# A change to a kernel

A Trainium2 kernel in Tile for eight cores. Each change is traced through the code before it is run; then its result is given, and at the end why.

## The inputs

From the reference program:

~~~python
D_MODEL = 1024
BATCH = 1
SEQ = 512
DEPTH = 2
HEAD_DIM = 64
ROPE_THETA = 10000.0
EPS = 1e-6
Q_BLOCK = 128
A_HEADS = 4
MOBA_BLOCK = 256
MOBA_TOPK = 3
B_HEADS = 8
B_KV_HEADS = 2
WINDOW = 128
C_HEADS = 4
C_HALF = HEAD_DIM // 2
N_BRANCH = 3
D_FF = 2816
CONV_W = 3
A_W = A_HEADS * HEAD_DIM
B_QW = B_HEADS * HEAD_DIM
B_KVW = B_KV_HEADS * HEAD_DIM
C_W = C_HEADS * HEAD_DIM
IN_SIZES = (A_W, A_W, A_W, B_QW, B_KVW, B_KVW, C_W, C_W, C_W, N_BRANCH * D_MODEL)
IN_COLS = sum(IN_SIZES)
SPLIT_POINTS = tuple(np.cumsum(IN_SIZES)[:-1].tolist())
kernel_name = "hybrid_moba_swa_diff_convglu"
_drawn_inputs = setup_float32
def setup_float32(seed: int = 0) -> dict:
    key = jax.random.key(0)
    ks = jax.random.split(key, 24)
    n = jax.random.normal
    f32 = jnp.float32
    def gain(k, shape):
        return 1.0 + 0.02 * n(k, shape, f32)
    return {
        "x": n(ks[0], (BATCH, SEQ, D_MODEL), f32),
        "attn_norm": gain(ks[1], (DEPTH, D_MODEL)),
        "w_in": n(ks[2], (DEPTH, D_MODEL, IN_COLS), f32) * D_MODEL ** -0.5,
        "qn_a": gain(ks[3], (DEPTH, HEAD_DIM)),
        "kn_a": gain(ks[4], (DEPTH, HEAD_DIM)),
        "qn_b": gain(ks[5], (DEPTH, HEAD_DIM)),
        "kn_b": gain(ks[6], (DEPTH, HEAD_DIM)),
        "sinks": 0.5 * n(ks[7], (DEPTH, B_HEADS), f32),
        "qn_c": gain(ks[8], (DEPTH, C_HALF)),
        "kn_c": gain(ks[9], (DEPTH, C_HALF)),
        "lam_q1": 0.1 * n(ks[10], (DEPTH, C_HALF), f32),
        "lam_k1": 0.1 * n(ks[11], (DEPTH, C_HALF), f32),
        "lam_q2": 0.1 * n(ks[12], (DEPTH, C_HALF), f32),
        "lam_k2": 0.1 * n(ks[13], (DEPTH, C_HALF), f32),
        "subln": gain(ks[14], (DEPTH, HEAD_DIM)),
        "w_pa": n(ks[15], (DEPTH, A_W, D_MODEL), f32) * A_W ** -0.5,
        "w_pb": n(ks[16], (DEPTH, B_QW, D_MODEL), f32) * B_QW ** -0.5,
        "w_pc": n(ks[17], (DEPTH, C_W, D_MODEL), f32) * C_W ** -0.5,
        "w_out": n(ks[18], (DEPTH, D_MODEL, D_MODEL), f32) * D_MODEL ** -0.5,
        "mlp_norm": gain(ks[19], (DEPTH, D_MODEL)),
        "w_up": n(ks[20], (DEPTH, D_MODEL, 2 * D_FF), f32) * D_MODEL ** -0.5,
        "conv_w": 0.5 * n(ks[21], (DEPTH, CONV_W, 2 * D_FF), f32),
        "conv_b": 0.01 * n(ks[22], (DEPTH, 2 * D_FF), f32),
        "w_down": n(ks[23], (DEPTH, D_FF, D_MODEL), f32) * D_FF ** -0.5,
    }
def setup_float32(seed=0):
    import zlib
    import numpy as np
    out = dict(_drawn_inputs(seed))
    spreads = {}
    factors = {'qn_a': 8.0,
     'kn_a': 8.0,
     'qn_b': 8.0,
     'kn_b': 8.0,
     'sinks': 200.0,
     'qn_c': 5.146,
     'kn_c': 4.636,
     'subln': 4.746,
     'mlp_norm': 3.711,
     'conv_b': 6.311}
    for name, (base, spread) in spreads.items():
        noise = np.random.default_rng([zlib.crc32(name.encode()), seed]).standard_normal(out[name].shape)
        drawn = base * np.exp(spread * noise) if base else spread * noise
        out[name] = __import__('jax').numpy.asarray(drawn.astype(out[name].dtype))
    for name, factor in factors.items():
        out[name] = (out[name] * factor).astype(out[name].dtype)
    return out
def setup_inputs():
    return {k: jnp.asarray(v).astype(jnp.bfloat16) for k, v in setup_float32(0).items()}
~~~

## The kernel

This version passes the check below. Parts that the changes do not touch are left out, as marked.

~~~python
import math
import concourse.bass as bass
import numpy as np
from concourse import mybir
ALU = mybir.AluOpType
AF = mybir.ActivationFunctionType
AX = mybir.AxisListType
BF = mybir.dt.bfloat16
F16 = mybir.dt.float16
F32 = mybir.dt.float32
I32 = mybir.dt.int32
D = 1024
S = 512
NL = 2
FF = 2816
FL = FF // 8
HS = S // 2
# ... lines 18 to 20 left out
MT = [(0, 128), (128, 128), (256, 96)]
QK = 384
# ... lines 23 to 61 left out
def kernel(tc, ins, outs):
    nc = tc.nc
    out = outs[0]
    V, A, T, G = nc.vector, nc.scalar, nc.tensor, nc.gpsimd
# ... lines 66 to 68 left out
    cmask_d = nc.inline_tensor(mask_np, name="cmask_tab")
    bmask_d = nc.inline_tensor(_band_mask(), name="bmask_tab")
    id_d = nc.inline_tensor(np.eye(128, dtype=np.float32), name="id_tab")
    with (
        tc.sbuf_pool(name="const", bufs=1) as cp,
        tc.sbuf_pool(name="wts", bufs=1) as wp,
# ... lines 75 to 83 stand in the diff
        nc.sync.dma_start(out=xin[:], in_=ins["x"][0].rearrange("(c p) d -> p c d", p=128))
        pid = nc.sync.partition_id()
        half = nc.sync.snap(pid // 2)
        quad = nc.sync.snap(pid // 4)
        id32 = cp.tile([128, 128], F32, name="id32")
        nc.scalar.dma_start(out=id32[:], in_=id_d[:, :])
# ... lines 90 to 95 stand in the diff
        def load_qkv(l):
            wi = w3(l)
            wq = wp.tile([128, 8, 576], BF, name="wq")
            B0, C0 = 768, 1536
            for dst, off in ((0, pid * 64 + B0), (128, quad * 64 + (B0 + 512)), (64, half * 64), (192, half * 64 + 256),
                             (256, half * 64 + C0), (320, half * 64 + (C0 + 256)), (384, quad * 64 + (B0 + 640)),
                             (448, half * 64 + 512), (512, half * 64 + (C0 + 512))):
                nc.sync.dma_start(out=wq[:, :, dst:dst + 64], in_=wi[:, :, bass.ds(off, 64)])
            W[l]["qkv"] = wq
        def load_gates(l, hold=None):
            wg = wp.tile([128, 8, 3, 128], BF, name="wg")
            if hold is not None:
                V.tensor_copy(wg[:, 0, :, 0], hold[:, 0:3])
            for b in range(3):
                nc.sync.dma_start(out=wg[:, :, b, :], in_=w3(l)[:, :, bass.ds(pid * 128 + (2304 + b * 1024), 128)])
            W[l]["g"] = wg
        def load_proj(l, hold=None):
            wpj = wp.tile([128, 8, 128], BF, name="wpj")
            if hold is not None:
                V.tensor_copy(wpj[:, 0:5:4, 0], hold[:, 0:2])
            nc.sync.dma_start(out=wpj[0:64, :, :], in_=ins["w_pb"][l].rearrange("(h p) c -> p h c", p=64))
            nc.sync.dma_start(out=wpj[64:128, 0:4, :], in_=ins["w_pa"][l].rearrange("(h p) c -> p h c", p=64))
            nc.sync.dma_start(out=wpj[64:128, 4:8, :], in_=ins["w_pc"][l].rearrange("(h p) c -> p h c", p=64))
            W[l]["p"] = wpj
        def load_out(l, hold=None):
            wo = wp.tile([128, 8, 128], BF, name="wo")
            if hold is not None:
# ... lines 123 to 129 stand in the diff
            for hh in range(2):
# ... lines 131 to 136 stand in the diff
            wui = ins["w_up"][l].rearrange("(k p) c -> p k c", p=128)
            nc.sync.dma_start(out=wu[:, :, 0:352], in_=wui[:, :, bass.ds(pid * FL, FL)])
            nc.sync.dma_start(out=wu[:, :, 352:704], in_=wui[:, :, bass.ds(pid * FL + FF, FL)])
            W[l]["u"] = wu
            wd = wp.tile([128, 3, 1024], BF, name="wd")
            if hold is not None:
                V.tensor_copy(wd[0:96, 1:3, 0], hold[0:96, 0:2])
            nc.sync.dma_start(out=wd[:, 0:2, :], in_=ins["w_down"][l, 0:256, :].rearrange("(m p) c -> p m c", p=128))
            nc.sync.dma_start(out=wd[0:96, 2, :], in_=ins["w_down"][l, 256:352, :])
            W[l]["d"] = wd
# ... lines 147 to 167 stand in the diff
        V.tensor_copy(idb[:], id32[:])
        ones32 = cp.tile([128, 128], F32, name="ones32")
        V.memset(ones32[:], 1.0)
        onesb = cp.tile([128, 128], BF, name="onesb")
        V.memset(onesb[:], 1.0)
        V.memset(amask[:, 0:256], 0.0)
        cq = cp.tile([128, 8], F32, name="cq")
        V.memset(cq[:, 0:4], 1.0 / 64)
# ... lines 176 to 192 stand in the diff
            V.tensor_scalar(gb[:, 0:128], pb[:, 0:128], 0.125, None, ALU.mult)
            V.tensor_copy(gb[:, 128:256], pb[:, 128:256])
            V.tensor_scalar(gb[:, 256:320], pb[:, 256:320], 32.0 ** -0.5, None, ALU.mult)
            V.tensor_copy(gb[:, 320:384], pb[:, 320:384])
            lamr = cp.tile([128, 128], F32, name="lamr")
            V.tensor_copy(lamr[:], pb[:, 384:512])
            pb2 = pmm.tile([128, 512], F32, name="mm")
# ... lines 200 to 209 left out
            V.tensor_reduce(ls[:, 0:2], lp[:].rearrange("p (a b) -> p a b", b=32), AX.X, ALU.add)
            A.activation(ls[:, 2:4], ls[:, 0:2], AF.Exp)
            nlam = cp.tile([128, 1], F32, name="nlam")
            V.tensor_scalar(nlam[:], ls[:, 3:4], ls[:, 2:3], -li, ALU.subtract, ALU.add)
            cos = cp.tile([128, 4, QK], F32, name="cos")
            sin = cp.tile([128, 4, QK], F32, name="sin")
# ... lines 216 to 233 stand in the diff
            SUB.append(sub)
            SINK.append(sink)
            NLAM.append(nlam)
# ... lines 237 to 253 stand in the diff
            V.tensor_scalar(y.bitcast(I32), v.bitcast(I32), -0.5, 1597463007.0, ALU.mult, ALU.add)
            t = kp.tile([128, 16], F32, name=f"nt_{tag}")
            for _ in range(iters):
                V.tensor_tensor(t[:, 0:n], y, y, ALU.mult)
                V.scalar_tensor_tensor(t[:, 0:n], t[:, 0:n], -0.5, v, ALU.mult, ALU.mult)
                V.scalar_tensor_tensor(y, t[:, 0:n], 1.5, y, ALU.add, ALU.mult)
        slots = {}
        shared = []
        for l in range(NL):
            for hf in range(2):
                for nm, shp, dt in (("x1", [128, 8, HS], F16), ("s1", [128, 8, 2], F32), ("y", [128, 8, HS], F16),
                                    ("m", [128, 8, HS], F16), ("x2", [128, 8, HS], F16), ("s2", [128, 8, 2], F32),
                                    ("r", [128, 8, HS], F16)):
                    if l == 0:
                        t = sp.tile(shp, dt, name=f"{nm}_{hf}")
                        shared.append(t[:])
                    else:
                        t = slots[nm, 0, hf]
                    slots[nm, l, hf] = t
        for hf in range(2):
            t = sp.tile([128, 2, 1024], BF, name=f"of_{hf}")
# ... lines 275 to 281 stand in the diff
            t = cp.tile([128, HS], F32, name=f"xa{hf}")
            V.tensor_copy(t[:], xps[:, 2 * hf:2 * hf + 2, :].rearrange("p c d -> p (c d)"))
            xres.append(t)
        with tc.collective(replica_groups=CORES, shared_outs=shared, sems=30) as cc:
            sem_it = iter(cc.sems)
            def gather(key, src, ns=2500, **pat):
                dst = slots[key]
                sem = next(sem_it)
                if not pat:
# ... lines 291 to 298 stand in the diff
                xg = kp.tile([128, HS], F16, name="xg")
                V.tensor_scalar(xg[:], xr[:], gn[:, gi:gi + 1], None, ALU.mult)
                wx = gather((f"x{which}", l, hf), xg[:], ns=None)
                sq = kp.tile([128, HS], BF, name="sqx")
                A.activation(sq[:], xr[:], AF.Square)
                ps = pmm.tile([128, 512], F32, name="mm")
                for c in range(2):
                    T.matmul(ps[:, c:c + 1], sq[:, c * 128:(c + 1) * 128], onesb[:, 0:1], start=True, stop=True)
                st = kp.tile([128, 2], F32, name="stx")
                V.tensor_copy(st[:], ps[:, 0:2])
# ... lines 309 to 325 stand in the diff
                rb = cp.tile([128, HS], F32, name=f"rb{which}{hf}")
# ... lines 327 to 334 stand in the diff
                    QT[l] = dp2.tile([128, 4, 384], F16, name="qt")
                    QS[l] = dp2.tile([128, 3, 4, 64], F16, name="qs")
# ... lines 337 to 364 stand in the diff
                    for o, e in ((0, 32), (256, 16)):
                        n = 8 * e
                        src = qk[:, o:o + n].rearrange("p (g h e) -> p g h e", h=2, e=e)
                        dst = a2[:, o:o + n].rearrange("p (g h e) -> p g h e", h=2, e=e)
                        sn = SIN[l][:, c, o:o + n].rearrange("p (g h e) -> p g h e", h=2, e=e)
                        for h in range(2):
# ... lines 371 to 383 stand in the diff
                    V.tensor_tensor(nt[:, 0:384].rearrange("p (g e) -> p g e", e=192)[:, :, 0:64],
                                    a1[:, 0:128].rearrange("p (g e) -> p g e", e=64),
                                    rq[:, 0:2].unsqueeze(2).to_broadcast([128, 2, 64]), ALU.mult)
                    V.tensor_tensor(nt[:, 512:640].rearrange("p (g e) -> p g e", e=64),
                                    a1[:, 128:256].rearrange("p (g e) -> p g e", e=64),
                                    rq[:, 2:4].unsqueeze(2).to_broadcast([128, 2, 64]), ALU.mult)
                    V.tensor_tensor(nt[:, 256:576].rearrange("p (g e) -> p g e", e=160)[:, :, 0:32],
                                    a1[:, 256:320].rearrange("p (g e) -> p g e", e=32),
                                    rq[:, 4:6].unsqueeze(2).to_broadcast([128, 2, 32]), ALU.mult)
# ... lines 393 to 406 stand in the diff
                den = kp.tile([128, 8], F32, name="den")
# ... lines 408 to 414 stand in the diff
                    p = kp.tile([128, 512], F16, name=f"p{g % 3}")
                    A.activation(p[:, 0:n], sm[:, 0:n], AF.Exp, bias=nm[:, g:g + 1], scale=-1.0, accum_out=den[:, g:g + 1])
                    return p
                def diag(g):
                    dg = kp.tile([128, 128], F16, name=f"dgp{g % 3}")
# ... lines 420 to 426 stand in the diff
                    pT = kp.tile([128, 512], F16, name="pT")
                    if on_act:
                        A.activation(pT[:, 0:n], tp[:, 0:n], AF.Copy)
                    else:
                        V.tensor_copy(pT[:, 0:n], tp[:, 0:n])
                    return pT
                wp_ = []
                for ci in range(2):
                    c = hf * 2 + ci
                    blks = [c] if c == 0 else [c - 1, c]
# ... lines 437 to 478 stand in the diff
                xs = slots["x1", l, hf]
                for b in range(3):
                    gp = pmm.tile([128, 512], F32, name="mm")
                    for k in range(8):
                        T.matmul(gp[:, 0:HS], w["g"][:, k, b, :], xs[:, k, :], start=k == 0, stop=k == 7)
# ... lines 484 to 489 stand in the diff
                pB = pmm.tile([128, 512], F32, name="mm")
                pAC = pmm.tile([128, 512], F32, name="mm")
                for R in range(8):
                    T.matmul(pB[:, 0:HS], w["p"][0:64, R, :], ys[0:64, R, :], start=R == 0, stop=R == 7)
                for g in range(2):
                    dst = pAC[:, g * HS:(g + 1) * HS].rearrange("p (c q j) -> p c q j", c=2, q=2)
# ... lines 496 to 509 left out
            def outp(l, hf):
                w = W[l]
                ms = slots["m", l, hf]
                po = pmm.tile([128, 512], F32, name="mm")
                for k in range(8):
                    T.matmul(po[:, 0:HS], w["o"][:, k, :], ms[:, k, :], start=k == 0, stop=k == 7)
# ... lines 516 to 522 stand in the diff
                rb = row_bcast(2, hf, r)
# ... lines 524 to 557 stand in the diff
                pr = pmm.tile([128, 512], F32, name="mm")
                for k in range(8):
                    T.matmul(pr[:, 0:HS], id16[:], rs[:, k, :], start=k == 0, stop=k == 7)
                if l + 1 < NL:
                    xr3 = cp.tile([128, HS], F32, name=f"xa{hf}")
                    V.tensor_tensor(xr3[:], pr[:, 0:HS], XB[l, hf][:], ALU.add)
                    xres[hf] = xr3
                    norm_send(l + 1, 1, hf, xr3)
# ... lines 566 to 617 stand in the diff
~~~

## The check

Each version is built for the chip and then run in the instruction-level simulator with its race detector on. The run must end, and the outputs must be finite and agree with the reference within bounds. A version can fail by a data race, a semaphore race, a deadlock, NaN or inf, wrong values, a read of memory that it has not written, or a refusal by the build. The simulator fills memory that was never written with NaN and refuses most reads of bytes that still belong to an earlier tile. Tile gives a tile its slot at its first write; tiles of one tag take their slots in the order in which the code first writes them, while other ready work may be reordered; a deadlock over slots is found when the kernel is built.

## Change 1, to the kernel above

~~~diff
--- before.py
+++ after.py
@@ -75,9 +75,9 @@
         tc.sbuf_pool(name="slots", bufs=1) as sp,
         tc.sbuf_pool(name="heads", bufs=2) as dp2,
         tc.sbuf_pool(name="work", bufs=2) as kp,
-        tc.psum_pool(name="psmm", bufs=3) as pmm,
-        tc.psum_pool(name="pss", bufs=2) as pss,
-        tc.psum_pool(name="pst", bufs=2) as pst,
+        tc.psum_pool(name="psmm", bufs=2) as pmm,
+        tc.psum_pool(name="psu", bufs=3) as psu,
+        tc.psum_pool(name="psa", bufs=2) as psa,
         tc.psum_pool(name="pso", bufs=1) as pso,
     ):
         xin = cp.tile([128, 4, 128], BF, name="xin")
@@ -90,6 +90,12 @@
         grow = cp.tile([4, 128], BF, name="grow")
         nc.scalar.dma_start(out=grow[0:2, :], in_=ins["attn_norm"][:, :])
         nc.scalar.dma_start(out=grow[2:4, :], in_=ins["mlp_norm"][:, :])
+        prow = cp.tile([1, NL, 577], BF, name="prow")
+        def load_params(lst):
+            for nm, o, n in lst:
+                nc.scalar.dma_start(out=prow[:, :, o:o + n], in_=ins[nm][:, :].unsqueeze(0))
+        load_params((("qn_b", 0, 64), ("qn_a", 64, 64), ("kn_b", 128, 64), ("kn_a", 192, 64),
+                     ("qn_c", 256, 32), ("kn_c", 320, 32)))
         W = [{}, {}]
         def w3(l):
             return ins["w_in"][l].rearrange("(k p) c -> p k c", p=128)
@@ -123,7 +129,7 @@
                 V.tensor_copy(wo[:, 0, 0:1], hold[:, 0:1])
             nc.sync.dma_start(out=wo[:], in_=ins["w_out"][l].rearrange("(k p) c -> p k c", p=128))
             W[l]["o"] = wo
-        def load_mlp(l, hold=None):
+        def load_cw(l, hold=None):
             cw = wp.tile([4, 704], BF, name="cw")
             if hold is not None:
                 V.tensor_copy(cw[:, 0:353:352], hold[0:4, 0:2])
@@ -131,6 +137,7 @@
                 nc.sync.dma_start(out=cw[0:3, hh * FL:(hh + 1) * FL], in_=ins["conv_w"][l, :, bass.ds(pid * FL + hh * FF, FL)])
                 nc.sync.dma_start(out=cw[3:4, hh * FL:(hh + 1) * FL], in_=ins["conv_b"][l:l + 1, bass.ds(pid * FL + hh * FF, FL)])
             W[l]["cw"] = cw
+        def load_mlp(l, hold=None):
             wu = wp.tile([128, 8, 704], BF, name="wu")
             if hold is not None:
                 V.tensor_copy(wu[:, 0, 0:353:352], hold[:, 0:2])
@@ -147,21 +154,16 @@
         load_qkv(0)
         ropeb = cp.tile([128, 4, 144], F32, name="ropeb")
         nc.scalar.dma_start(out=ropeb[:], in_=rope_d[:, :].rearrange("(c p) e -> p c e", p=128))
+        load_params((("lam_q1", 384, 32), ("lam_q2", 416, 32), ("lam_k1", 448, 32), ("lam_k2", 480, 32), ("subln", 512, 64)))
+        nc.sync.dma_start(out=prow[:, :, 576:577], in_=ins["sinks"][:, bass.ds(pid, 1)].unsqueeze(0), allow_slow_non_contiguous=True)
+        for o in (288, 352):
+            V.tensor_copy(prow[:, :, o:o + 32], prow[:, :, o - 32:o])
         sel = cp.tile([128, 64], F16, name="sel")
         nc.sync.dma_start(out=sel[:], in_=sel_d[bass.ds(pid, 1), :, :].rearrange("o p f -> (o p) f"))
         amask = cp.tile([128, 512], F32, name="amask")
         nc.sync.dma_start(out=amask[:, 256:512], in_=cmask_d[bass.ds(pid, 1), :, :].rearrange("o p f -> (o p) f"))
         bmask = cp.tile([128, 256], F32, name="bmask")
         nc.scalar.dma_start(out=bmask[:], in_=bmask_d[:, :])
-        prow = cp.tile([1, NL, 577], BF, name="prow")
-        for nm, o, n in (("qn_b", 0, 64), ("qn_a", 64, 64), ("kn_b", 128, 64), ("kn_a", 192, 64),
-                         ("qn_c", 256, 32), ("kn_c", 320, 32),
-                         ("lam_q1", 384, 32), ("lam_q2", 416, 32), ("lam_k1", 448, 32), ("lam_k2", 480, 32),
-                         ("subln", 512, 64)):
-            nc.scalar.dma_start(out=prow[:, :, o:o + n], in_=ins[nm][:, :].unsqueeze(0))
-        nc.sync.dma_start(out=prow[:, :, 576:577], in_=ins["sinks"][:, bass.ds(pid, 1)].unsqueeze(0), allow_slow_non_contiguous=True)
-        for o in (288, 352):
-            V.tensor_copy(prow[:, :, o:o + 32], prow[:, :, o - 32:o])
         id16 = cp.tile([128, 128], F16, name="id16")
         V.tensor_copy(id16[:], id32[:])
         idb = cp.tile([128, 128], BF, name="idb")
@@ -176,17 +178,12 @@
         V.memset(cq[:, 4:8], 1.0 / 32)
         mhalf = cp.tile([128, 2], F32, name="mhalf")
         V.memset(mhalf[:], -0.5)
-        nat = []
-        for c in range(4):
-            n_ = cp.tile([128, 768], F16, name=f"nat{c}")
-            V.memset(n_[:], 0.0)
-            nat.append(n_)
         gps = pmm.tile([128, 512], F32, name="mm")
         T.matmul(gps[:, 0:4], grow[0:4, :], idb[0:4, 0:4], start=True, stop=True)
         gn = cp.tile([128, 4], F32, name="gn")
         V.tensor_copy(gn[:], gps[:, 0:4])
         COS, SIN, SUB, NSINK, SINK, NLAM = [], [], [], [], [], []
-        def prep_params(l):
+        def prep_params(l, engs):
             gb = cp.tile([128, QK], F32, name="gb")
             pb = pmm.tile([128, 512], F32, name="mm")
             T.matmul(pb[:], onesb[0:1, :], prow[:, l, 0:512], start=True, stop=True)
@@ -216,18 +213,19 @@
             g64 = gb[:, 0:256].rearrange("p (g h e) -> p g h e", h=2, e=32)
             g32 = gb[:, 256:384].rearrange("p (g h e) -> p g h e", h=2, e=16)
             for c in range(4):
+                E = engs[c]
                 co = cos[:, c, 0:256].rearrange("p (g e) -> p g e", e=32)
-                V.tensor_tensor(co, gb[:, 0:256].rearrange("p (g e) -> p g e", e=32),
+                E.tensor_tensor(co, gb[:, 0:256].rearrange("p (g e) -> p g e", e=32),
                                 ropeb[:, c, 0:32].unsqueeze(1).to_broadcast([128, 8, 32]), ALU.mult)
                 co = cos[:, c, 256:384].rearrange("p (g e) -> p g e", e=16)
-                V.tensor_tensor(co, gb[:, 256:384].rearrange("p (g e) -> p g e", e=16),
+                E.tensor_tensor(co, gb[:, 256:384].rearrange("p (g e) -> p g e", e=16),
                                 ropeb[:, c, 96:112].unsqueeze(1).to_broadcast([128, 8, 16]), ALU.mult)
                 s64 = sin[:, c, 0:256].rearrange("p (g h e) -> p g h e", h=2, e=32)
                 s32 = sin[:, c, 256:384].rearrange("p (g h e) -> p g h e", h=2, e=16)
                 for h in range(2):
-                    V.tensor_tensor(s64[:, :, h, :], g64[:, :, 1 - h, :],
+                    E.tensor_tensor(s64[:, :, h, :], g64[:, :, 1 - h, :],
                                     ropeb[:, c, 32 + 32 * h:64 + 32 * h].unsqueeze(1).to_broadcast([128, 4, 32]), ALU.mult)
-                    V.tensor_tensor(s32[:, :, h, :], g32[:, :, 1 - h, :],
+                    E.tensor_tensor(s32[:, :, h, :], g32[:, :, 1 - h, :],
                                     ropeb[:, c, 112 + 16 * h:128 + 16 * h].unsqueeze(1).to_broadcast([128, 4, 16]), ALU.mult)
             COS.append(cos)
             SIN.append(sin)
@@ -237,17 +235,19 @@
         CWT, DIAG = [], []
         def prep_conv(l):
             cps = pmm.tile([128, 512], F32, name="mm")
-            cwt = cp.tile([128, 6, 4], F32, name="cwt")
-            dg = cp.tile([128, 6, 3, 128], F16, name="dg")
+            cwt = dp2.tile([128, 6, 4], F32, name="cwt")
+            dg = dp2.tile([128, 6, 3, 128], F16, name="dg")
             for m in range(6):
                 o, n = MT[m % 3]
                 o += FL * (m // 3)
                 T.matmul(cps[0:n, m * 4:m * 4 + 4], W[l]["cw"][0:4, o:o + n], idb[0:4, 0:4], start=True, stop=True)
-            for m in range(6):
+            for g in range(2):
+                A.activation(cwt[:, 3 * g:3 * g + 2, :], cps[:, 12 * g:12 * g + 8].rearrange("p (m j) -> p m j", j=4), AF.Copy)
+                A.activation(cwt[0:96, 3 * g + 2, :], cps[0:96, 12 * g + 8:12 * g + 12], AF.Copy)
+            for m in (0, 3, 1, 4, 2, 5):
                 n = MT[m % 3][1]
-                V.tensor_copy(cwt[0:n, m, :], cps[0:n, m * 4:m * 4 + 4])
                 for j in range(3):
-                    V.tensor_scalar(dg[0:n, m, j, :], id16[0:n, :], cwt[0:n, m, j:j + 1], None, ALU.mult)
+                    A.activation(dg[0:n, m, j, :], id16[0:n, :], AF.Copy, scale=cwt[0:n, m, j:j + 1])
             CWT.append(cwt)
             DIAG.append(dg)
         def rsqrt(y, v, n, tag, iters=2):
@@ -275,7 +275,7 @@
             slots["of", 0, hf] = t
             shared.append(t[:])
         xres = []
-        xps = pst.tile([128, 4, 128], BF, name="tp")
+        xps = psa.tile([128, 4, 128], BF, name="a")
         for c in range(4):
             T.transpose(xps[:, c, :], xin[:, c, :], idb[:])
         for hf in range(2):
@@ -291,8 +291,8 @@
                     pat = {"repeat": "R p f -> S p R f"}
                 inc = cc.remote_dma_broadcast_einops(dst[:], src, remote_sem=sem, **pat)
                 if ns is None:
-                    return lambda t: cc.wait_inc(sem, inc, acquire=[dst[:]], expected_ns=t)
-                cc.wait_inc(sem, inc, acquire=[dst[:]], expected_ns=ns)
+                    return lambda t: cc.wait_inc(sem, inc, acquire=[dst[:]])
+                cc.wait_inc(sem, inc, acquire=[dst[:]])
                 return dst
             def norm_send(l, which, hf, xr):
                 gi = l + (0 if which == 1 else 2)
@@ -309,17 +309,21 @@
                 ws = gather((f"s{which}", l, hf), st[:], ns=None)
                 wx(2000)
                 ws(0)
+                return xg
             def row_scale(l, which, hf):
                 s = slots[f"s{which}", l, hf]
-                v = kp.tile([128, 2], F32, name="rv")
+                v = kp.tile([128, 2], F32, name=f"rv{which}")
                 V.tensor_reduce(v[:], s[:].rearrange("p r c -> p c r"), AX.X, ALU.add)
                 V.tensor_scalar(v[:], v[:], 1.0 / D, EPS, ALU.mult, ALU.add)
-                r = kp.tile([128, 2], F32, name="rr")
+                r = kp.tile([128, 2], F32, name=f"rr{which}")
                 G.tensor_tensor(r[:], v[:], mhalf[:], ALU.pow)
                 return v, r
             def row_bcast(which, hf, r):
-                dgr = kp.tile([128, 2, 128], F32, name="dgr")
-                ps = pmm.tile([128, 512], F32, name="mm")
+                dgr = cp.tile([128, 2, 128], F32, name=f"dgr{which}")
+                if which == 1:
+                    ps = psa.tile([128, 512], F32, name="a")
+                else:
+                    ps = psu.tile([128, 512], F32, name="u")
                 for c in range(2):
                     V.tensor_scalar(dgr[:, c, :], id32[:], r[:, c:c + 1], None, ALU.mult)
                     T.matmul(ps[:, c * 128:(c + 1) * 128], ones32[:], dgr[:, c, :], start=True, stop=True)
@@ -327,8 +331,14 @@
                 A.activation(rb[:], ps[:, 0:HS], AF.Copy)
                 return rb
             for hf in range(2):
-                norm_send(0, 1, hf, xres[hf])
+                hold = norm_send(0, 1, hf, xres[hf])
+            nat = []
+            for c in range(4):
+                n_ = cp.tile([128, 768], F16, name=f"nat{c}")
+                V.memset(n_[:], 0.0)
+                nat.append(n_)
             QT, QS, V16, RB, TH, XB, U16 = {}, {}, {}, {}, {}, {}, {}
+            clock = [0.0]
             def qkv(l, hf):
                 w = W[l]
                 if hf == 0:
@@ -337,28 +347,13 @@
                     V16[l] = dp2.tile([128, 4, 192], F16, name="v16")
                 qt, qs, v16 = QT[l], QS[l], V16[l]
                 xs = slots["x1", l, hf]
-                qks = []
-                for ci in range(2):
-                    cs = slice(ci * 128, (ci + 1) * 128)
-                    qk = pmm.tile([128, 512], F32, name="mm")
-                    for k in range(8):
-                        T.matmul(qk[:, 0:QK], xs[:, k, cs], w["qkv"][:, k, 0:QK], start=k == 0, stop=k == 7)
-                    qks.append(qk)
-                vp = pmm.tile([128, 512], F32, name="mm")
-                for ci in range(2):
-                    cs = slice(ci * 128, (ci + 1) * 128)
-                    for k in range(8):
-                        T.matmul(vp[:, ci * 192:(ci + 1) * 192], xs[:, k, cs], w["qkv"][:, k, QK:576], start=k == 0, stop=k == 7)
-                v, r = row_scale(l, 1, hf)
+                qks, a1s, a2s = [], [], []
                 st = kp.tile([128, 2, 8], F32, name="stq")
-                a1s = []
-                for ci in range(2):
+                def rope(ci):
                     c = hf * 2 + ci
                     qk = qks[ci]
                     sq = kp.tile([128, QK], F32, name="sqq")
                     A.activation(sq[:], qk[:, 0:QK], AF.Square)
-                    V.tensor_reduce(st[:, ci, 0:4], sq[:, 0:256].rearrange("p (g e) -> p g e", e=64), AX.X, ALU.add)
-                    V.tensor_reduce(st[:, ci, 4:8], sq[:, 256:384].rearrange("p (g e) -> p g e", e=32), AX.X, ALU.add)
                     a1 = kp.tile([128, QK], F32, name="a1")
                     V.tensor_tensor(a1[:], qk[:, 0:QK], COS[l][:, c, :], ALU.mult)
                     a2 = kp.tile([128, QK], F32, name="a2")
@@ -371,13 +366,35 @@
                             V.tensor_tensor(dst[:, :, h, :], src[:, :, 1 - h, :], sn[:, :, h, :], ALU.mult)
                     G.tensor_tensor(a1[:], a1[:], a2[:], ALU.add)
                     a1s.append(a1)
-                    A.activation(v16[:, c, :], vp[:, ci * 192:(ci + 1) * 192], AF.Copy, scale=r[:, ci:ci + 1])
+                    V.tensor_reduce(st[:, ci, 0:4], sq[:, 0:256].rearrange("p (g e) -> p g e", e=64), AX.X, ALU.add)
+                    V.tensor_reduce(st[:, ci, 4:8], sq[:, 256:384].rearrange("p (g e) -> p g e", e=32), AX.X, ALU.add)
+                for ci in range(2):
+                    cs = slice(ci * 128, (ci + 1) * 128)
+                    qk = pmm.tile([128, 512], F32, name="mm")
+                    for k in range(8):
+                        T.matmul(qk[:, 0:QK], xs[:, k, cs], w["qkv"][:, k, 0:QK], start=k == 0, stop=k == 7)
+                    qks.append(qk)
+                    yield 1.5, 0.0, 0
+                    rope(ci)
+                    yield 0.0, 0.0, 0
+                t_rope = clock[0] + 2.2
+                v, r = row_scale(l, 1, hf)
+                vp = pmm.tile([128, 512], F32, name="mm")
+                for ci in range(2):
+                    cs = slice(ci * 128, (ci + 1) * 128)
+                    for k in range(8):
+                        T.matmul(vp[:, ci * 192:(ci + 1) * 192], xs[:, k, cs], w["qkv"][:, k, QK:576], start=k == 0, stop=k == 7)
+                yield 1.9, 0.0, 0
+                for ci in range(2):
+                    A.activation(v16[:, hf * 2 + ci, :], vp[:, ci * 192:(ci + 1) * 192], AF.Copy, scale=r[:, ci:ci + 1])
+                yield 0.0, max(0.0, t_rope - clock[0]), 0
                 ev = kp.tile([128, 2], F32, name="ev")
                 V.tensor_scalar(ev[:], v[:], EPS, None, ALU.mult)
                 V.tensor_tensor(st[:], st[:], cq[:].unsqueeze(1).to_broadcast([128, 2, 8]), ALU.mult)
                 V.tensor_tensor(st[:], st[:], ev[:].unsqueeze(2).to_broadcast([128, 2, 8]), ALU.add)
                 rq2 = kp.tile([128, 2, 8], F32, name="rq")
                 rsqrt(rq2[:].rearrange("p a b -> p (a b)"), st[:].rearrange("p a b -> p (a b)"), 16, "q")
+                yield 0.0, 2.0, 0
                 for ci in range(2):
                     c = hf * 2 + ci
                     a1, rq, nt = a1s[ci], rq2[:, ci, :], nat[c]
@@ -393,14 +410,16 @@
                     V.tensor_tensor(nt[:, 640:704].rearrange("p (g e) -> p g e", e=32),
                                     a1[:, 320:384].rearrange("p (g e) -> p g e", e=32),
                                     rq[:, 6:8].unsqueeze(2).to_broadcast([128, 2, 32]), ALU.mult)
-                    tk = pst.tile([128, 512], F32, name="tp")
+                    yield 0.0, 0.9, 0
+                    tk = psa.tile([128, 512], F32, name="a")
                     for g, o in enumerate((0, 512, 640)):
                         T.matmul(tk[:, 128 * g:128 * g + 128], nt[:, o:o + 128], id16[:], start=True, stop=True)
-                    A.activation(qt[:, c, :], tk[:, 0:384], AF.Copy)
-                    tq = pst.tile([128, 512], F32, name="tp")
+                    tq = psa.tile([128, 512], F32, name="a")
                     for g in range(3):
                         T.matmul(tq[:, 64 * g:64 + 64 * g], nt[:, 128 + 128 * g:256 + 128 * g], sel[:], start=True, stop=True)
+                    A.activation(qt[:, c, :], tk[:, 0:384], AF.Copy)
                     A.activation(qs[:, :, c, :], tq[:, 0:192].rearrange("p (g e) -> p g e", e=64), AF.Copy)
+                    yield 0.6, 0.2 + 0.6 * ci, 0
                 RB[l, hf] = row_bcast(1, hf, r)
             def attn(l, hf):
                 qt, qs, v16 = QT[l], QS[l], V16[l]
@@ -408,7 +427,7 @@
                 nm = kp.tile([128, 8], F32, name="nm")
                 ytp = pso.tile([128, HS], F32, name="o")
                 def softmax(g, lhsT, rhs, n, mk, init):
-                    s = pss.tile([128, 512], F32, name="sc")
+                    s = psa.tile([128, 512], F32, name="a")
                     T.matmul(s[:, 0:n], lhsT, rhs, start=True, stop=True)
                     sm = kp.tile([128, 512], F32, name="sm")
                     V.tensor_tensor_reduce(sm[:, 0:n], s[:, 0:n], mk, -1.0, init, ALU.add, ALU.min, nm[:, g:g + 1])
@@ -420,7 +439,7 @@
                     V.tensor_scalar(dg[:], id16[:], den[:, g:g + 1], None, ALU.mult)
                     return dg
                 def transposed(terms, n, on_act):
-                    tp = pst.tile([128, 512], F32, name="tp")
+                    tp = psa.tile([128, 512], F32, name="a")
                     for b in range(n // 128):
                         for i, (p, dg) in enumerate(terms):
                             T.matmul(tp[:, b * 128:(b + 1) * 128], p[:, b * 128:(b + 1) * 128], dg[:], start=i == 0, stop=i == len(terms) - 1)
@@ -437,42 +456,53 @@
                     n = 128 * len(blks)
                     p = softmax(ci, qt[:, c, 0:128], qt[:, blks[0]:blks[-1] + 1, 128:256], n, bmask[:, 256 - n:256], SINK[l][:, 1:2])
                     wp_.append((p, blks, n))
+                yield 0.25, 0.7, 0
                 es = kp.tile([128, 2], F32, name="es")
                 A.activation(es[:], nm[:, 0:2], AF.Exp, bias=SINK[l][:, 0:1])
                 nb = 2 * (hf + 1)
                 n = 128 * nb
                 mk = amask[:, 512 - n:512]
                 qsl = [qs[:, g, 2 * hf:2 * hf + 2, :].rearrange("p c e -> p (c e)") for g in range(3)]
-                pA = softmax(2, qsl[0], qt[:, 0:nb, 128:256], n, mk, 3.0e38)
+                p0 = softmax(3, qsl[1], qt[:, 0:nb, 256:384], n, mk, 3.0e38)
                 V.tensor_tensor(den[:, 0:2], den[:, 0:2], es[:], ALU.add)
                 V.reciprocal(den[:, 0:2], den[:, 0:2])
+                yield 0.2, 0.7, 0
+                p1 = softmax(4, qsl[2], qt[:, 0:nb, 256:384], n, mk, 3.0e38)
+                yield 0.2, 0.7, 0
                 for ci in range(2):
                     p, blks, nn = wp_[ci]
                     pT = transposed([(p, diag(ci))], nn, True)
+                    yield 0.25, 0.6, 0
                     for b, kc in enumerate(blks):
                         T.matmul(ytp[0:64, ci * 128:(ci + 1) * 128], v16[:, kc, 0:64], pT[:, b * 128:(b + 1) * 128], start=b == 0, stop=b == len(blks) - 1)
-                p0 = softmax(3, qsl[1], qt[:, 0:nb, 256:384], n, mk, 3.0e38)
-                p1 = softmax(4, qsl[2], qt[:, 0:nb, 256:384], n, mk, 3.0e38)
-                V.reciprocal(den[:, 2:5], den[:, 2:5])
+                    yield 0.15, 0.0, 0
+                V.reciprocal(den[:, 3:5], den[:, 3:5])
                 V.tensor_scalar(den[:, 4:5], den[:, 4:5], NLAM[l][:], None, ALU.mult)
                 pT = transposed([(p0, diag(3)), (p1, diag(4))], n, False)
-                o = pss.tile([128, 512], F32, name="sc")
+                yield 0.6, 0.0, 0
+                pA = softmax(2, qsl[0], qt[:, 0:nb, 128:256], n, mk, 3.0e38)
+                yield 0.2, 0.5, 0
+                o = psa.tile([128, 512], F32, name="a")
                 for b in range(nb):
                     T.matmul(o[:, 0:64], pT[:, b * 128:(b + 1) * 128], v16[:, b, 128:192], start=b == 0, stop=b == nb - 1)
                 so = kp.tile([128, 64], F32, name="so")
                 vv = kp.tile([128, 4], F32, name="vv")
                 A.activation(so[:], o[:, 0:64], AF.Square, accum_out=vv[:, 0:1])
+                V.reciprocal(den[:, 2:3], den[:, 2:3])
                 V.tensor_scalar(vv[:, 1:2], vv[:, 0:1], 1.0 / 64, EPS, ALU.mult, ALU.add)
                 G.tensor_tensor(vv[:, 2:3], vv[:, 1:2], mhalf[:, 0:1], ALU.pow)
+                yield 0.2, 0.6, 0
+                pT = transposed([(pA, diag(2))], n, False)
                 yc = kp.tile([128, 64], F16, name="yc")
-                pT = transposed([(pA, diag(2))], n, False)
+                V.scalar_tensor_tensor(yc[:], o[:, 0:64], vv[:, 2:3], SUB[l][:], ALU.mult, ALU.mult)
+                yield 0.4, 0.7, 0
                 for b in range(nb):
                     T.matmul(ytp[64:128, 0:128], v16[:, b, 64:128], pT[:, b * 128:(b + 1) * 128], start=b == 0, stop=b == nb - 1)
-                V.scalar_tensor_tensor(yc[:], o[:, 0:64], vv[:, 2:3], SUB[l][:], ALU.mult, ALU.mult)
                 T.matmul(ytp[64:128, 128:256], yc[:], id16[:], start=True, stop=True)
                 yt = kp.tile([128, HS], F16, name="yt")
                 V.tensor_copy(yt[:], ytp[:])
                 gather(("y", l, hf), yt[:])
+                yield 0.4, 0.0, 1
             def gates(l, hf):
                 w = W[l]
                 TH[l, hf] = th = cp.tile([128, 3, HS], F16, name=f"th{hf}")
@@ -484,6 +514,7 @@
                     z = kp.tile([128, HS], F32, name="z")
                     V.tensor_tensor(z[:], gp[:, 0:HS], RB[l, hf][:], ALU.mult)
                     A.activation(th[:, b, :], z[:], AF.Tanh, scale=0.5)
+                    yield 1.05, 0.0, 1
             def proj(l, hf):
                 w, th = W[l], TH[l, hf]
                 ys = slots["y", l, hf]
@@ -516,7 +547,8 @@
                 XB[l, hf] = xr2 = cp.tile([128, HS], F32, name=f"xb{hf}")
                 V.scalar_tensor_tensor(xr2[:], po[:, 0:HS], 0.5, xres[hf][:], ALU.mult, ALU.add)
                 norm_send(l, 2, hf, xr2)
-            def mlp(l, hf):
+            ST = {}
+            def mlp_up(l, hf):
                 w = W[l]
                 xs = slots["x2", l, hf]
                 _, r = row_scale(l, 2, hf)
@@ -524,34 +556,60 @@
                 U16[l, hf] = u16 = cp.tile([128, 6, HS + 2], F16, name=f"u16{hf}")
                 if hf == 0:
                     V.memset(u16[:, :, 0:2], 0.0)
+                else:
+                    for a in range(0, 6, 3):
+                        V.tensor_copy(u16[:, a:a + 2, 0:2], U16[l, 0][:, a:a + 2, HS:HS + 2])
+                        V.tensor_copy(u16[0:96, a + 2, 0:2], U16[l, 0][0:96, a + 2, HS:HS + 2])
                 at = kp.tile([128, 3, HS], F16, name="at")
-                sg = kp.tile([128, 3, HS], F32, name="sg")
-                for m in (0, 3, 1, 4, 2, 5):
-                    o, n = MT[m % 3]
-                    o += FL * (m // 3)
-                    up = pmm.tile([128, 512], F32, name="mm")
-                    for k in range(8):
-                        T.matmul(up[0:n, 0:HS], w["u"][:, k, o:o + n], xs[:, k, :], start=k == 0, stop=k == 7)
-                    if hf:
-                        V.tensor_copy(u16[0:n, m, 0:2], U16[l, 0][0:n, m, HS:HS + 2])
-                    V.tensor_tensor(u16[0:n, m, 2:2 + HS], up[0:n, 0:HS], rb[0:n, :], ALU.mult)
-                    cv = pss.tile([128, 512], F32, name="sc")
+                sg = cp.tile([128, 3, HS], F32, name="sg")
+                ST[l, hf] = rb, u16, at, sg
+                rb, u16, at, sg = ST[l, hf]
+                ups = {}
+                def up_(p):
+                    o, n = MT[p]
+                    up = psu.tile([128, 2, HS], F32, name="u")
+                    for g in range(2):
+                        for k in range(8):
+                            T.matmul(up[0:n, g, :], w["u"][:, k, o + g * FL:o + g * FL + n], xs[:, k, :], start=k == 0, stop=k == 7)
+                        yield 1.05, 0.0, 2
+                    V.tensor_tensor(u16[0:n, p:p + 4:3, 2:2 + HS], up[0:n], rb[0:n, :].unsqueeze(1).to_broadcast([n, 2, HS]), ALU.mult)
+                def conv_(p):
+                    o, n = MT[p]
+                    cv = psu.tile([128, 2, HS], F32, name="u")
+                    for g in range(2):
+                        for j in range(3):
+                            T.matmul(cv[0:n, g, :], DIAG[l][0:n, p + 3 * g, j, 0:n], u16[0:n, p + 3 * g, j:j + HS], start=j == 0, stop=j == 2)
+                    A.activation(sg[0:n, p, :], cv[0:n, 0, :], AF.Silu, bias=CWT[l][0:n, p, 3:4])
+                    V.scalar_tensor_tensor(at[0:n, p, :], cv[0:n, 1, :], CWT[l][0:n, p + 3, 3:4], sg[0:n, p, :], ALU.add, ALU.mult)
+                for p in range(3):
+                    yield from up_(p)
+                    if p:
+                        conv_(p - 1)
+                        yield 0.7, 0.0, 2
+            def mlp_down(l, hf):
+                w = W[l]
+                rb, u16, at, sg = ST[l, hf]
+                n = MT[2][1]
+                cv = psu.tile([128, 2, HS], F32, name="u")
+                for g in range(2):
                     for j in range(3):
-                        T.matmul(cv[0:n, 0:HS], DIAG[l][0:n, m, j, 0:n], u16[0:n, m, j:j + HS], start=j == 0, stop=j == 2)
-                    if m < 3:
-                        A.activation(sg[0:n, m, :], cv[0:n, 0:HS], AF.Silu, bias=CWT[l][0:n, m, 3:4])
+                        T.matmul(cv[0:n, g, :], DIAG[l][0:n, 2 + 3 * g, j, 0:n], u16[0:n, 2 + 3 * g, j:j + HS], start=j == 0, stop=j == 2)
+                A.activation(sg[0:n, 2, :], cv[0:n, 0, :], AF.Silu, bias=CWT[l][0:n, 2, 3:4])
+                V.scalar_tensor_tensor(at[0:n, 2, :], cv[0:n, 1, :], CWT[l][0:n, 5, 3:4], sg[0:n, 2, :], ALU.add, ALU.mult)
+                yield 0.7, 1.0, 2
+                pt = cp.tile([128, 8, HS], F16, name="pt")
+                for j2 in range(4):
+                    dp = psu.tile([128, 2, HS], F32, name="u")
+                    for g in range(2):
+                        j = 2 * j2 + g
+                        for m in range(3):
+                            n = MT[m][1]
+                            T.matmul(dp[:, g, :], w["d"][0:n, m, j * 128:(j + 1) * 128], at[0:n, m, :], start=m == 0, stop=m == 2)
+                    if j2 % 2:
+                        V.tensor_copy(pt[:, 2 * j2:2 * j2 + 2, :], dp[:])
                     else:
-                        V.scalar_tensor_tensor(at[0:n, m - 3, :], cv[0:n, 0:HS], CWT[l][0:n, m, 3:4], sg[0:n, m - 3, :], ALU.add, ALU.mult)
-                pt = kp.tile([128, 8, HS], F16, name="pt")
-                for j in range(8):
-                    dp = pmm.tile([128, 512], F32, name="mm")
-                    for m in range(3):
-                        n = MT[m][1]
-                        T.matmul(dp[:, 0:HS], w["d"][0:n, m, j * 128:(j + 1) * 128], at[0:n, m, :], start=m == 0, stop=m == 2)
-                    if j % 2:
-                        V.tensor_copy(pt[:, j, :], dp[:, 0:HS])
-                    else:
-                        A.activation(pt[:, j, :], dp[:, 0:HS], AF.Copy)
+                        A.activation(pt[:, 2 * j2:2 * j2 + 2, :], dp[:], AF.Copy)
+                    yield 0.85, 0.0, 2
                 gather(("r", l, hf), pt[:], rearrange="R p S f -> S p R f")
             def total(l, hf):
                 rs = slots["r", l, hf]
@@ -566,52 +624,60 @@
                 else:
                     xo = kp.tile([128, HS], BF, name="xo")
                     V.tensor_tensor(xo[:], pr[:, 0:HS], XB[l, hf][:], ALU.add)
-                    tp = pst.tile([128, 2, 128], BF, name="tp")
+                    tp = psa.tile([128, 2, 128], BF, name="a")
                     for b in range(2):
                         T.transpose(tp[:, b, :], xo[:, b * 128:(b + 1) * 128], idb[:])
                     on = kp.tile([128, 2, 128], BF, name="on")
                     V.tensor_copy(on[:], tp[:])
                     of = gather(("of", 0, hf), on[:], repeat="R p c d -> S p c (R d)")
                     nc.sync.dma_start(out=out[0, hf * HS:(hf + 1) * HS, :].rearrange("(c p) d -> p c d", p=128), in_=of[:])
-            hold = slots["x1", 0, 1][:, 0, 0:4]
             load_gates(0, hold)
             load_proj(0, hold)
             load_out(0, hold)
+            load_cw(0, hold)
             load_mlp(0, hold)
-            prep_params(0)
-            qkv(0, 0)
-            attn(0, 0)
-            gates(0, 0)
-            proj(0, 0)
-            outp(0, 0)
-            qkv(0, 1)
-            load_qkv(1)
-            attn(0, 1)
-            gates(0, 1)
-            load_gates(1)
-            prep_params(1)
-            proj(0, 1)
-            load_proj(1)
-            outp(0, 1)
-            load_out(1)
-            prep_conv(0)
-            mlp(0, 0)
-            total(0, 0)
-            qkv(1, 0)
-            attn(1, 0)
-            gates(1, 0)
-            proj(1, 0)
-            outp(1, 0)
-            mlp(0, 1)
-            load_mlp(1)
-            total(0, 1)
-            prep_conv(1)
-            qkv(1, 1)
-            attn(1, 1)
-            gates(1, 1)
-            proj(1, 1)
-            outp(1, 1)
-            mlp(1, 0)
-            total(1, 0)
-            mlp(1, 1)
-            total(1, 1)
+            def stream(hf):
+                for l in range(NL):
+                    yield from qkv(l, hf)
+                    if l + 1 < NL and hf == 1:
+                        load_qkv(1)
+                    yield from attn(l, hf)
+                    t_y = clock[0] + 4.4
+                    if l == 0 and hf == 0:
+                        prep_conv(0)
+                        load_cw(1)
+                    yield from gates(l, hf)
+                    if l + 1 < NL and hf == 1:
+                        load_gates(1)
+                    yield 0.0, max(0.0, t_y - clock[0]), 0
+                    proj(l, hf)
+                    if l + 1 < NL and hf == 1:
+                        load_proj(1)
+                        prep_params(1, (V, V, V, V))
+                    yield 1.8, 6.2, 0
+                    outp(l, hf)
+                    if l + 1 < NL and hf == 1:
+                        load_out(1)
+                    yield 1.9, 5.0, 2
+                    yield from mlp_up(l, hf)
+                    yield from mlp_down(l, hf)
+                    if l + 1 < NL and hf == 1:
+                        load_mlp(1)
+                        prep_conv(1)
+                    yield 0.0, 4.5, 0
+                    total(l, hf)
+                    yield 1.8, 4.5, 0
+            prep_params(0, (V, V, G, G))
+            with tc.manual_schedule(engines={mybir.EngineType.PE}):
+                live = [[0.0, 0, hf, stream(hf)] for hf in range(2)]
+                while live:
+                    ready = [e for e in live if e[0] <= clock[0] + 0.05]
+                    e = min(ready, key=lambda e: (e[1], e[2])) if ready else min(live, key=lambda e: (e[0], e[2]))
+                    clock[0] = max(clock[0], e[0])
+                    try:
+                        pe, lat, cls = next(e[3])
+                    except StopIteration:
+                        live.remove(e)
+                        continue
+                    clock[0] += pe
+                    e[0], e[1] = clock[0] + lat, cls
~~~

### Trace

**Step 1. Hunks in order.**
- Pools: `psmm` 3→2, `pss`/`pst` replaced by `psu` 3 and `psa` 2, `pso` stays at 1.
- `prow` and its loads move up, split into two `load_params` calls; the 288/352 copies move.
- `load_cw` is split from `load_mlp`.
- `nat` allocation and memset move after the first `norm_send`.
- `prep_params(l, engs)` may use GpSimd.
- `prep_conv`: `cwt`, `dg` into `dp2`, built on ScalarE.
- `xps` moves to tag "a"; `expected_ns` is dropped; `norm_send` returns `xg`.
- `rv`, `rr` and `dgr` are tagged by `which`; `row_bcast` uses "a" or "u".
- `qkv`, `attn`, `gates` become generators; `attn` reorders its softmaxes; `yc` moves.
- `mlp` becomes `mlp_up` and `mlp_down` with paired tiles [128,2,256].
- The driver interleaves two streams by a `clock`, inside `tc.manual_schedule(engines={mybir.EngineType.PE})`.

**Step 2. Banks.** 2+3+2+1 = 8 banks. A [128,2,256] F32 tile is 2048 bytes, exactly one bank. The PSUM page gives 8 banks of 2 KiB, so the pools fit with none spare.

**Step 3. Parameters.** Does anything read `prow` early? All eleven names and `sinks` are loaded before `prep_params(0, (V, V, G, G))`. The copies `prow[:, :, o - 32:o]` for 288 and 352 read 256:288 and 320:352, which `qn_c` and `kn_c` load. The GpSimd operands `gb`, `ropeb`, `cos`, `sin` are SBUF, so the no-PSUM rule is kept.

**Step 4. Hold and conv.** `hold` is `xg`, 256 columns of F16, written before the loads read it; each load's hold copy has its target columns overwritten by DMA. In `prep_conv` group g reads `cps` columns 12g..12g+12; full rows for m=0,1 of the group, 96 rows for the third. All were written by the transposing matmuls. Layer 0's `cw` is loaded before `prep_conv(0)`, and `load_cw(1)` comes after it.

**Step 5. Paired MLP tiles.** `u16[0:n, p:p+4:3, ...]` gives p and p+3 (for p=2: 2 and 5). In one bank group g=0 finishes before g=1 starts, so the second `start` clears bits that no later matmul of g=0 needs.

The hf=1 halo copy now sits at the start of `mlp_up`. Could it read `U16[l, 0]` before stream 0 wrote it? Both streams have class 2 there, and ties go to hf 0. Stream 0's yields in `mlp_up` have zero latency, so it remains ready and is chosen ahead of a class-2 stream 1 until `mlp_down`. Stream 0 enters first, so the halo is written first. `sg` has one slot, but the last read of it is emitted in `mlp_down` before its first yield.

**Step 6. Streams, start.** Entries are (time, class, hf).
- Stream 0: qk 1.5, rope, qk 3.0, `t_rope`=5.2, vp 4.9, then latency 0.3 to 5.2.
- Stream 1 starts in that gap: qk, clock 6.4. Stream 0 does rsqrt, due 8.4.
- Stream 1: qk 7.9, vp 9.8. Stream 0: `nat` at 9.8, due 10.7. Stream 1: rsqrt at 10.1, due 12.1.
- Stream 0: tk/tq at 10.7, clock 11.3; second `nat` at 11.5; stream 1 `nat` at 12.1; stream 0 tk/tq at 12.4, clock 13.0, due 13.8.
- Stream 1: tk/tq 13.0→13.6, due 13.8.

Stream 0 thus enters `attn` at 13.8, with stream 1 only slightly behind.

**Step 7. Streams, attention.**
- 13.8 stream 0 g0,g1 → 14.05. Stream 1 `nat`, due 14.95.
- 14.75 stream 0 g3 → 14.95. Stream 1 tk/tq → 15.55, due 16.35.
- 15.65 stream 0 g4 → 15.85, due 16.55.
- 16.35 stream 1 enters `attn`: g0,g1 → 16.6.
- 16.6 stream 0 transposed ci=0 → 16.85, due 17.45.
- 17.3 stream 1 g3 → 17.5.
- 17.5 stream 0 first `ytp` write → 17.65; transposed ci=1 → 17.9, due 18.5.
- 18.2 stream 1 g4 → 18.4, due 19.1.
- 18.5 stream 0 `ytp` ci=1 → 18.65; transposed(3,4) → 19.25; g2 → 19.45, due 19.95.
- 19.45 stream 1 transposed ci=0 → 19.7, due 20.3.
- 19.95 stream 0 `o` → 20.15, due 20.75.
- 20.3 stream 1: first `ytp` write.
- 20.75 stream 0 transposed(pA), clock at least 21.15, due 0.7 later: its last `ytp` writes.

**Step 8. Tags "p0", "pT" and "a" under this order.** Tag "p0" holds g0 and g3 of stream 0, so stream 1's g0 exp waits for stream 0's transposed ci=0. That matmul follows stream 1's two scores on PE. The scores empty into the two `sm` slots, which frees "a", so the transposed matmul gets a bank and the wait resolves. `pT` has two slots and each stream keeps one pending, which fits. `o` is held over a yield, but its release needs only `yc`, which needs no later PE work.

**Step 9. Tag "o" of `pso`.** `ytp = pso.tile([128, HS], F32, name="o")` with `tc.psum_pool(name="pso", bufs=1)`: one slot for both streams. Stream 0's `ytp` gets it at its first write and frees it only after `V.tensor_copy(yt[:], ytp[:])`. That copy needs stream 0's matmuls into `ytp[64:128, ...]`, emitted after 20.75. Stream 1's `T.matmul(ytp[0:64, ...])` with ci=0 is emitted at 20.3.

Does anything let the later matmuls pass? PE stands in `manual_schedule`, whose name and hand-kept clock say that PE keeps code order. The hardware reorder window moves only LDWEIGHTS; the Trainium skill's TensorE page says MATMULs stay in program order. So stream 1's matmul waits for a slot that stream 0's later matmul must free, on the same in-order queue.

Could another engine free it? The only readers of stream 0's `ytp` come after its final PE writes. Nothing closes the cycle. The old driver ran `attn(0, 0)` to its end before `attn(0, 1)`, so one slot was enough there.

**Step 10. Remaining places.** `total`'s tail and `mlp_down` pair their indices correctly: `pt[:, 2*j2:2*j2+2]` for j2=0..3 fills 8. The inner lines of `proj` are left out. The body of `manual_schedule` is not shown either, so strict order on PE is inferred from its use.

**Step 11. Weighing.** Operands, banks and halo order closed. The slot cycle on `pso` follows from the driver's own constants, with a margin of about 1.5 units, and does not depend on simulated timing. It is met while the kernel is built. The forecast is a deadlock over the single "o" slot in layer 0's attention; the remaining doubt is whether the manual schedule really pins PE order.

Verdict before the run: it deadlocks (chance of passing: 17 in 100).

### Result

The version deadlocked.

~~~text
concourse.bass_interp.DeadlockException: Deadlock detected!
Tile u160_1982 (needed by I-1983, InstMemset from kernel.py::558) is waiting for a slot of tag 'u160' (without tag= or offset=, a tile's tag is its name) of pool 'const' (bufs=1); all of that tag's slots are held by u160_1064.
Tile wpj_948 (needed by I-949, InstDMACopy from kernel.py::122) is waiting for a slot of tag 'wpj' (without tag= or offset=, a tile's tag is its name) of pool 'wts' (bufs=1); all of that tag's slots are held by wpj_248.
Tile wo_1049 (needed by I-1050, InstDMACopy from kernel.py::130) is waiting for a slot of tag 'wo' (without tag= or offset=, a tile's tag is its name) of pool 'wts' (bufs=1); all of that tag's slots are held by wo_253.
Tile wd_1430 (needed by I-1431, InstDMACopy from kernel.py::151) is waiting for a slot of tag 'wd' (without tag= or offset=, a tile's tag is its name) of pool 'wts' (bufs=1); all of that tag's slots are held by wd_266.
Tile cw_760 (needed by I-761, InstDMACopy from kernel.py::137) is waiting for a slot of tag 'cw' (without tag= or offset=, a tile's tag is its name) of pool 'wts' (bufs=1); all of that tag's slots are held by cw_256.
Tile o_599 (needed by I-679, InstMatmult from kernel.py::477) is waiting for a slot of tag 'o' (without tag= or offset=, a tile's tag is its name) of pool 'pso' (bufs=1); all of that tag's slots are held by o_536.
If the tiles on a line above must be live at the same time, raise bufs= for their tag or give some of them another tag.
Core 0, ins I-680, InstMatmult from kernel.py::477 deadlocked waiting for instruction I-679, InstMatmult from kernel.py::477 to start in instruction I-680
Core 0, ins I-684, InstMatmult from kernel.py::445 deadlocked waiting for instruction I-680, InstMatmult from kernel.py::477 to start in instruction I-684
Core 0, ins I-685, InstMatmult from kernel.py::445 deadlocked waiting for instruction I-684, InstMatmult from kernel.py::445 to start in instruction I-685
[cut]
~~~

## Trying a fix

Step 9 found it: o_599, stream 1's ytp, waits at I-679 for the one slot of tag 'o' held by o_536, stream 0's; I-680, I-684 and I-685 queue behind. Two live halves need room without a ninth bank, and one bank holds both.

~~~diff
--- before.py
+++ after.py
@@ -340,4 +340,5 @@
             QT, QS, V16, RB, TH, XB, U16 = {}, {}, {}, {}, {}, {}, {}
             clock = [0.0]
+            ytb = pso.tile([128, 2, HS], F32, name="o")
             def qkv(l, hf):
                 w = W[l]
@@ -426,5 +427,5 @@
                 den = kp.tile([128, 8], F32, name="den")
                 nm = kp.tile([128, 8], F32, name="nm")
-                ytp = pso.tile([128, HS], F32, name="o")
+                ytp = ytb[:, hf, :]
                 def softmax(g, lhsT, rhs, n, mk, init):
                     s = psa.tile([128, 512], F32, name="a")
~~~

One [128, 2, 256] F32 tile fills one bank, so the total stays at eight and neither stream's ytp waits for a slot. Each accumulation group runs from start to stop between two yields, so no start clears bits of an open group. Accesses by the two halves may be serialised, but only on earlier work. Risks are a second slot cycle over 'p0', 'pT' or 'sg', and the left-out lines of proj with two 'mm' slots; the order checked for them closes. Chance of passing: 77 in 100.

The patched version passed the check.

The run confirms the repair in the check; the patched version was not run on a chip. It cures the fault: the halves of `ytb` stay live together in one bank, and the driver's interleaving is kept. The two streams now share one bank at the same time, so one stream's copy and the other's matmuls may wait for each other. That serialising was not measured. The lines of `proj` that are left out could not be checked by reading, so the try's claim that the order closes there rests on the passing run alone.

## Why change 1 failed

The deciding rule: under a fixed TensorE order, a matmul that is a tile's first write, when all of that tile's tag's slots are held by other tiles, must not stand ahead of a matmul whose completion must come before any of those slots can be freed. The order comes from `tc.manual_schedule` and the driver's yields, and the message's chain of starts bears it out. Before the change, `attn(0, 0)` was called and traced to its end before `attn(0, 1)`, which kept one "o" slot enough.

On a chip. The build stops while the instructions are being ordered, so no program exists and nothing reaches a chip.

The trace in hindsight. The forecast was right, and by the real cause; steps 7 and 9 decided it and hold. A recount gives 20.3 for stream 1's first `ytp` write. Stream 0's closing writes are due at 21.85, which is 20.75 plus 0.4 of TensorE time and 0.7 of latency, and are emitted at 22.05, after stream 1's transposed(3,4); the margin of about 1.5 holds.

The doubt of steps 10 and 11, whether `manual_schedule` pins TensorE order, rested on an inference from its use; the message's chain of starts settles it. The halo order of step 5 and the "a" and `pT` slots of step 8 were not refuted: the patched version leaves the driver's yields as they were and passed.

To carry over. When sequential calls become interleaved generators under a fixed TensorE order, check each tag with a slot that can be held across a `yield`: no TensorE instruction may wait, directly or through another engine, for a slot whose release needs TensorE work emitted later. A first write on another engine may be emitted before the holder's last use, as with "p0" in step 8, if the TensorE work that frees the slot does not stand behind work that needs that write.
